# A change to a kernel

A Trainium2 kernel in raw Bass. Each change is traced through the code before it is run; then its result is given, and at the end why.

## The inputs

From the reference program:

~~~python
D_MODEL = 1024
BATCH = 1
SEQ = 256
DEPTH = 2
GRID_W = 64
CTX_LEN = 256
EPS = 1e-6
D_FF = 2816
LRU_WIDTH = 512
LRU_HEADS = 8
LRU_HEAD_DIM = LRU_WIDTH // LRU_HEADS
CONV_WIDTH = 4
CONV_LEFT = 2
RG_C = 8.0
MLP_GROUPS = 4
MLP_GROUP_DIM = 128
MLP_WIDTH = MLP_GROUPS * MLP_GROUP_DIM
CHUNK = 128
ROWS_PER_CHUNK = CHUNK // GRID_W
MIX_WIDTH = LRU_WIDTH + MLP_WIDTH
IN_PROJ_WIDTH = 2 * LRU_WIDTH + 2 * MLP_WIDTH
N_MOD = 9
kernel_name = "hybrid_rglru_chunkmlp_macaron_dit"
_drawn_inputs = setup_inputs
def setup_inputs(seed: int = 0) -> dict:
    key = jax.random.key(seed)
    ks = jax.random.split(key, 32)
    f32 = jnp.float32
    def nrm(k, shape, s):
        return jax.random.normal(k, shape, f32) * s
    def gain(k, shape):
        return 1.0 + 0.02 * jax.random.normal(k, shape, f32)
    u = jax.random.uniform(ks[20], (DEPTH, 2, LRU_WIDTH), f32, minval=0.9, maxval=0.999)
    a0 = u ** (1.0 / RG_C)
    lru_lambda = jnp.log(a0) - jnp.log1p(-a0)
    return {
        "x": nrm(ks[0], (BATCH, SEQ, D_MODEL), 1.0),
        "c": nrm(ks[1], (BATCH, D_MODEL), 1.0),
        "ctx": nrm(ks[2], (BATCH, CTX_LEN, D_MODEL), 1.0),
        "c_ctx": nrm(ks[3], (D_MODEL,), 1.0),
        "w_ada": nrm(ks[4], (DEPTH, D_MODEL, N_MOD * D_MODEL), 0.5 * D_MODEL ** -0.5),
        "b_ada": nrm(ks[5], (DEPTH, N_MOD * D_MODEL), 0.02),
        "ffn1_norm_g": gain(ks[6], (DEPTH, D_MODEL)),
        "ffn1_w_in": nrm(ks[7], (DEPTH, D_MODEL, 2 * D_FF), D_MODEL ** -0.5),
        "ffn1_w_out": nrm(ks[8], (DEPTH, D_FF, D_MODEL), D_FF ** -0.5),
        "mix_norm_g": gain(ks[9], (DEPTH, D_MODEL)),
        "w_in_mix": nrm(ks[10], (DEPTH, D_MODEL, IN_PROJ_WIDTH), D_MODEL ** -0.5),
        "lru_conv_w": nrm(ks[11], (DEPTH, CONV_WIDTH, LRU_WIDTH), CONV_WIDTH ** -0.5),
        "lru_conv_b": nrm(ks[12], (DEPTH, LRU_WIDTH), 0.02),
        "lru_w_r": nrm(ks[13], (DEPTH, 2, LRU_HEADS, LRU_HEAD_DIM, LRU_HEAD_DIM), LRU_HEAD_DIM ** -0.5),
        "lru_b_r": nrm(ks[14], (DEPTH, 2, LRU_WIDTH), 0.02),
        "lru_w_i": nrm(ks[15], (DEPTH, 2, LRU_HEADS, LRU_HEAD_DIM, LRU_HEAD_DIM), LRU_HEAD_DIM ** -0.5),
        "lru_b_i": nrm(ks[16], (DEPTH, 2, LRU_WIDTH), 0.02),
        "lru_lambda": lru_lambda,
        "sgu_norm_g": gain(ks[17], (DEPTH, MLP_WIDTH)),
        "sgu_w": nrm(ks[18], (DEPTH, MLP_GROUPS, CHUNK, CHUNK), CHUNK ** -0.5),
        "sgu_b": nrm(ks[19], (DEPTH, MLP_GROUPS, CHUNK), 0.02),
        "w_out_mix": nrm(ks[21], (DEPTH, MIX_WIDTH, D_MODEL), MIX_WIDTH ** -0.5),
        "ffn2_norm_g": gain(ks[22], (DEPTH, D_MODEL)),
        "ffn2_w_in": nrm(ks[23], (DEPTH, D_MODEL, 2 * D_FF), D_MODEL ** -0.5),
        "ffn2_w_out": nrm(ks[24], (DEPTH, D_FF, D_MODEL), D_FF ** -0.5),
        "final_norm_g": gain(ks[25], (D_MODEL,)),
    }
def setup_inputs(seed=0):
    import zlib
    import numpy as np
    out = dict(_drawn_inputs(seed))
    spreads = {}
    factors = {'ffn1_norm_g': 8.0,
     'mix_norm_g': 3.915,
     'lru_b_r': 37.353,
     'lru_b_i': 32.555,
     'sgu_norm_g': 8.0,
     'sgu_b': 8.0,
     'ffn2_norm_g': 8.0,
     'final_norm_g': 7.949,
     'lru_conv_b': 3.174}
    for name, (base, spread) in spreads.items():
        noise = np.random.default_rng([zlib.crc32(name.encode()), seed]).standard_normal(out[name].shape)
        drawn = base * np.exp(spread * noise) if base else spread * noise
        out[name] = __import__('jax').numpy.asarray(drawn.astype(out[name].dtype))
    for name, factor in factors.items():
        out[name] = (out[name] * factor).astype(out[name].dtype)
    return out
~~~

## The kernel

This version passes the check below. Parts that the changes do not touch are left out, as marked.

~~~python
from contextlib import ExitStack
import numpy as np
import concourse.bass as bass
from concourse import mybir
F32 = mybir.dt.float32
F32R = mybir.dt.float32r
ACT = mybir.ActivationFunctionType
ALU = mybir.AluOpType
AX_X = mybir.AxisListType.X
P = 128
D = 1024
KD = D // P
SEQ = 256
T = 512
DFF = 2816
KF = DFF // P
# ... lines 17 to 21 left out
SLOT = 8 * P
UP_SLOTS = 2 * KF
DOWN_SLOTS = 24
IN_SLOTS = 16
OUT_SLOTS = 8
LAYER_SLOTS = 2 * (UP_SLOTS + DOWN_SLOTS) + IN_SLOTS + OUT_SLOTS
SLOTS = DEPTH * LAYER_SLOTS
# ... lines 29 to 37 stand in the diff
SIDE = 3
SWEEP_LAG = 2
X_PIECES = 4
WARM_UP = 2
SUMS_DIRECT = 2
ADA_RING = 2
OUT_PIECES = (slice(0, 1), slice(1, 3), slice(3, 6))
OUT_LAST = slice(6, 8)
# ... lines 46 to 56 left out
def schedule():
    at, slot, mod, ffn, tile = {}, 0, 0, 0, 0
    for l in range(DEPTH):
        for i, part in enumerate(("ffn0", "mix", "ffn1")):
            n = 3 * l + i
            at["norm", n] = dict(mod=mod)
# ... lines 63 to 67 left out
            else:
                f = int(part[3])
                at[l, "up", f] = dict(slot=slot, mod=mod, ffn=ffn, mods=UP_MODS[l, f], first=RING_FROM)
                slot += UP_SLOTS
                mod += UP_MODS[l, f]
                at[l, "down", f] = dict(slot=slot, mod=mod, ffn=ffn, tile=tile, mods=DOWN_MODS[l, f], first=0)
                slot += DOWN_SLOTS
                mod += DOWN_MODS[l, f]
                ffn += 1
            tile += KD
    assert slot == SLOTS and mod == len(ADA_ORDER)
    return at
AT = schedule()
def build(nc, x_t, params, head_w, ada_w, weights, gate_w, sgu_w, sgu_b, out):
    with ExitStack() as ctx:
        def sb(name, shape, dt=F32, scope=ctx):
            return scope.enter_context(nc.sbuf_tensor(name, shape, dt))
        def sem(name):
            return ctx.enter_context(nc.semaphore(name))
        res = sb("res", [P, KD, T])
        with ExitStack() as down_scope:
            down_acc = [sb(f"down_acc{i}", [P, 2, D], F32, down_scope) for i in range(2)]
        with ExitStack() as end_scope:
            final = sb("final", [P, KD, SEQ], F32, end_scope)
        z_hi = sb("z_hi", [P, KD, T], F32R)
        z_lo = sb("z_lo", [P, KD, T], F32R)
        raw = sb("raw", [P, RING, SLOT])
        w_hi = sb("w_hi", [P, RING, SLOT], F32R)
# ... lines 96 to 103 stand in the diff
        n_shift = sb("n_shift", [P, DEPTH * 3, KD, 2])
        gates = sb("gates", [P, DEPTH * 3, KD, 2])
        par = sb("par", [P, N_PAR])
        c_cols = sb("c_cols", [P, KD, 32])
        ident = sb("ident", [P, P])
        ones = sb("ones", [P, P])
        lam_t = sb("lam_t", [P, 6, DEPTH * 2 * LT])
# ... lines 111 to 122 left out
        with ExitStack() as up_scope:
            sb("up_h_hi", [P, KF - 4, T], F32, up_scope)
            up_acc = [sb("up_acc0", [P, 2, D], F32, up_scope)]
            sb("up_h_lo", [P, KF - 4, T], F32, up_scope)
            up_acc.append(sb("up_acc1", [P, 2, D], F32, up_scope))
# ... lines 128 to 170 left out
        bank = [ctx.enter_context(nc.psum_tensor(f"bank{i}", [P, 512], F32)) for i in range(8)]
        pa, po, p_ada, p_misc = bank[0:4], bank[4:6], bank[6], bank[7]
        x_bank = pa[0:3] + po[1:2]
        def ss_bank(n, s):
            return ((po[0], pa[3]) if n == 0 else (p_misc, po[0]))[s]
        def spread_bank(n, s):
            return ((po[1], pa[3]) if n == 0 else (po[1], p_misc))[s]
# ... lines 178 to 185 stand in the diff
        par_in, out_done, mix_in, bd_in = sem("par_in"), sem("out_done"), sem("mix_in"), sem("bd_in")
        const_ready, cvec_ready = sem("const_ready"), sem("cvec_ready")
        prepped, pool_chain, dve_chain, act_chain = sem("prepped"), sem("pool_chain"), sem("dve_chain"), sem("act_chain")
        silu_ready, hid_ready = sem("silu_ready"), sem("hid_ready")
        hid_hi_ready, hid_lo_ready = sem("hid_hi_ready"), sem("hid_lo_ready")
        res_ready, sq_ready, sqsum_ready = sem("res_ready"), sem("sq_ready"), sem("sqsum_ready")
        lat_done, res_lat_ready, sq_lat_ready = sem("lat_done"), sem("res_lat_ready"), sem("sq_lat_ready")
        total_ready = sem("total_ready")
        ss_done, var_ready, rstd_ready = sem("ss_done"), sem("var_ready"), sem("rstd_ready")
        bcast_done = sem("bcast_done")
        gain_ready, base_gain_ready = sem("gain_ready"), sem("base_gain_ready")
        inverse_ready, again_done = sem("inverse_ready"), sem("again_done")
        final_ready, final_last_ready = sem("final_ready"), sem("final_last_ready")
        zt_ready, z_hi_ready, z_ready = sem("zt_ready"), sem("z_hi_ready"), sem("z_ready")
        copy_ready, xc_ready, gate_mm = sem("copy_ready"), sem("xc_ready"), sem("gate_mm")
        split_hi_ready, split_lo_ready = sem("split_hi_ready"), sem("split_lo_ready")
        ti_ready, exp_ready = sem("ti_ready"), sem("exp_ready")
        sqrt_ready, scan_ready = sem("sqrt_ready"), sem("scan_ready")
        gelu_ready, vvar_ready, vrstd_ready = sem("gelu_ready"), sem("vvar_ready"), sem("vrstd_ready")
        vn_ready, spatial_mm, zz_ready = sem("vn_ready"), sem("spatial_mm"), sem("zz_ready")
        y_ready, y_hi_ready, y_lo_ready = sem("y_ready"), sem("y_hi_ready"), sem("y_lo_ready")
        lam_ready, bd_zero, pad_zero = sem("lam_ready"), sem("bd_zero"), sem("pad_zero")
        block = ctx.enter_context(nc.Block())
        COLS = (slice(0, SEQ), slice(SEQ, T))
        LATENT, CONTEXT, BOTH = (COLS[0], COLS[0]), (COLS[1], COLS[1]), (slice(0, T), slice(0, T))
        ALONE = (COLS[0], slice(LAT0, LAT0 + SEQ))
        def all_of(n_streams):
            return BOTH if n_streams == 2 else ALONE
        def y_of(l):
            return (y_hi_alone, y_lo_alone, COLS[0]) if l == DEPTH - 1 else (y_hi, y_lo, slice(0, T))
        def y_count(l, k):
            return KD * l + Y_ORDER[l].index(k) + 1
# ... lines 218 to 220 left out
        MODS0 = 1
        HID_LO0 = 1
        def dft(n):
            return SEQ if n >= 5 else T
        def gate_banks(l, u):
            return pa[2:4] if l == DEPTH - 1 and u % 2 else [p_ada, p_misc]
        def streams(width):
            return 1 if width == SEQ else 2
        def halves(n):
            return sum(streams(dft(i)) for i in range(n))
# ... lines 231 to 243 stand in the diff
            both = range(streams(dft(n)))
            return [(k, s) for k in range(KD) for s in both] if n == 0 else [(k, s) for s in both for k in range(KD)]
        def z_piece(n, k, s):
            return KD * halves(n) + pieces(n).index((k, s)) + 1
        def split_rows(n):
            return () if n == 0 or streams(dft(n)) == 1 else (6, 7) if n % 3 == 2 else (7,)
        def split_before(n):
# ... lines 251 to 253 left out
        def tail_bank(d, s, n):
            if n % 3 == 2 and d < 2:
                return (p_ada, p_misc)[d]
            if n == 3 * DEPTH - 1 and d in (4, 5):
                return pa[d - 4]
            return po[d % 2] if s == 0 or d not in split_rows(n) else pa[3] if d == KD - 1 else p_ada
        @block.sync
        def _(sp):
            def slot_dma(s, r):
# ... lines 263 to 266 left out
                src = weights[s] if isinstance(s, int) else weights[bass.ds(s, 1)].rearrange("a p n -> p (a n)")
                sp.dma_start(raw[:, r, :], src).then_inc(raw_in[r], 16)
            def piece_dma(at, t):
                row = ring_piece(at, t)
                if row is None:
                    return
                mod, k = row
                u = mod * KD + k
                if u >= ADA_RING:
                    m, kk = divmod(u - ADA_RING, KD)
                    if kk == 0:
                        sp.wait_ge(acc_first, 2 * m + 2)
                    else:
                        sp.wait_ge(acc_done, acc_count(m, kk, 1))
# ... lines 281 to 292 left out
            for i in range(X_PIECES):
                rows = slice(i * KD // X_PIECES, (i + 1) * KD // X_PIECES)
                sp.dma_start(res[:, rows, :], x_t[:, rows, :]).then_inc(x_in[i], 16)
# ... lines 296 to 303 left out
            for l in range(DEPTH):
                for f in range(2):
                    up, down = AT[l, "up", f], AT[l, "down", f]
                    if l == DEPTH - 1 and f == 1:
                        run(stage(up["slot"]), UP_SLOTS // 4, 0)
                        run(stage(down["slot"]), DOWN_SLOTS // 4, 2)
                        continue
                    for t in range(UP_SLOTS):
                        piece_dma(up, t + ADA_RING)
                        piece_dma(down, t + ADA_RING - UP_SLOTS)
                        slot_dma(up["slot"] + 8 + t, t % RING)
                    for t in range(DOWN_SLOTS):
                        piece_dma(down, t + ADA_RING)
                        slot_dma(down["slot"] + 8 + t, t % RING)
                        if f == 0 and t == KD * down["mods"]:
                            sp.wait_ge(acc_done, acc_count(down["mod"] + down["mods"] - 1, KD - 1, 1))
                            for a in range(2):
                                sp.dma_start(bd[64 * a:64 * a + 64, :, 64 * a:64 * a + 64], gate_w[l, a]).then_inc(bd_in, 16)
                    if f == 0:
                        sp.wait_ge(slot_done, down["slot"] + DOWN_SLOTS)
                        sp.dma_start(ws[:], sgu_w[l]).then_inc(mix_in, 16)
                        sp.dma_start(bs[:], sgu_b[l].partition_broadcast(P)).then_inc(mix_in, 16)
                        body = stage(AT[l, "in"]["slot"])
                        run(body, IN_SLOTS // 4, 0)
                        sp.wait_ge(slot_done, AT[l, "out"]["slot"])
# ... lines 329 to 332 left out
            def out_dma(rows):
                sp.dma_start(out[:, rows, :], final[:, rows, :]).then_inc(out_done, 16)
            for i, rows in enumerate(OUT_PIECES):
                sp.wait_ge(final_ready, i + 1)
                out_dma(rows)
# ... lines 338 to 341 left out
        def _(pe):
            def product(bank, blk, r, x_hi, x_lo, k, part, start, stop, ahead=None):
                c = slice(blk * P, (blk + 1) * P)
                to, at = part
                high, low = (w_hi[:, r, c], w_lo[:, r, c]) if ahead is None else (ahead_hi[ahead][:, c], ahead_lo[ahead][:, c])
                for i, (w, x) in enumerate(((high, x_hi), (high, x_lo), (low, x_hi))):
# ... lines 348 to 366 stand in the diff
                    mm = pe.matmul(dst[:, j:j + 1], scr[:, src, m * P:(m + 1) * P], ones[:, 0:1],
                                   start=start and j == 0, stop=stop, skip_group_check=True)
                return mm
            def spread(dst, s):
                for j in range(2):
                    m = 2 * s + j
# ... lines 373 to 406 left out
            def norm(n):
# ... lines 408 to 414 left out
            def head_unit(b):
# ... lines 416 to 419 left out
                for k in range(KD):
                    for j in range(4):
                        m = pe.matmul((p_ada, p_misc)[b % 2][32 * j:32 * j + 32, 0:64], c_cols[:, k, :], w[:, k, :, j, :],
                                      start=(k == 0), stop=(k == KD - 1), tile_position=(0, 32 * j))
                m.then_inc(head_mm, 1)
            def first_slots(n, base, banks):
# ... lines 426 to 452 left out
                def row(k, s, slots):
                    c = slice(k * P, (k + 1) * P)
# ... lines 455 to 470 left out
                if not both:
                    z = row_cols(n, 0)
                    pe.wait_ge(hi_ready, base + 3)
                    for k in range(KD):
                        row(k, 0, (0, 1))
                        c = slice(k * P, (k + 1) * P)
                        for x in (z_hi, z_lo):
                            pe.matmul(banks[2][:, COLS[0]], w_hi[:, 2, c], x[:, k, z], start=(k == 0 and x is z_hi),
# ... lines 479 to 498 left out
            def up_stage(l, f):
                at = AT[l, "up", f]
# ... lines 501 to 508 left out
                    for k in range(KD):
                        m = product(pa[q], k, q, z_hi, z_lo, k, part, k == 0, k == KD - 1)
                    m.then_inc(slot_done, 1)
                pe.wait_ge(hid_ready, HID0 + at["ffn"] * KF)
                first_slots(n, at["slot"], pa[0:SIDE])
                for p in range(SIDE, 4):
                    slot(0, p)
# ... lines 516 to 522 stand in the diff
                            slot(i, p)
            def down_stage(l, f):
                at = AT[l, "down", f]
                n = 3 * l + 2 * f + 1
                ss = range(streams(dft(n - 1)))
                def row(d, dd):
                    for part, n_blk in enumerate((8, 8, 6)):
                        q = 3 * dd + part
                        pe.wait_ge(lo_ready, at["slot"] + 1 + (d - dd) * 3 + q)
                        if part == 0:
                            pe.wait_ge(res_ready, HID0 - 1 + at["tile"] + d)
                        for b in range(n_blk):
                            k = 8 * part + b
                            if dd == 0 and k in (0, KF - 2, KF - 1):
# ... lines 537 to 544 stand in the diff
                    pe.wait_ge(res_ready, HID0 - 1 + at["tile"] + d)
                    for s in ss:
                        for k in range(KF):
                            m = product(tail_bank(d, s, n), k % 8, (q + k // 8) % RING, h_hi, h_lo, k, (LATENT, CONTEXT)[s],
                                        k == 0, k == KF - 1)
                            if s == 0 and k == KF - 1:
                                m.then_inc(lat_done, 1)
# ... lines 552 to 557 left out
                if len(ss) == 2:
# ... lines 559 to 561 left out
                else:
# ... lines 563 to 565 left out
                    norm(n)
            def in_stage(l):
                at = AT[l, "in"]
# ... lines 569 to 573 left out
                for q in range(SIDE, IN_SLOTS):
# ... lines 575 to 582 left out
                    if kind == 1:
                        for kk in range(2):
                            k = 2 * t + kk
                            c = slice(kk * 512, kk * 512 + 512)
                            for m_ in range(wl // P):
                                tk = slice(m_ * P, m_ * P + P)
# ... lines 589 to 595 left out
                            m = product(dst, k, q % 4, z_hi, z_lo, k, part, k == 0, k == KD - 1)
                    m.then_inc(slot_done, 1)
                    if GATE_LAG <= q < GATE_LAG + 8:
                        u = q - GATE_LAG
                        t_, d_ = u // 2, u % 2
                        pe.wait_ge(xc_ready, 4 * l + t_ + 1)
                        if u == 0:
# ... lines 603 to 609 stand in the diff
                            pe.wait_ge(ti_ready, 8 * l + u - sets + 1)
                        if l == 0:
                            pe.wait_ge(split_lo_ready, LT + t_ + 1)
                        for kind_, dst in enumerate(gate_banks(l, u)):
                            b = kind_ * 8 + d_ * 4 + t_
                            if l == 0:
                                for i, (w, x) in enumerate(((bd_high, xc_high), (bd_high, xc_low), (bd_low, xc_high))):
# ... lines 617 to 620 left out
                    for g in {12: (0, 1), 13: (2,), 14: (3,)}.get(q, ()):
# ... lines 622 to 625 left out
                        dst = (p_ada, p_misc, po[0], po[1])[g]
# ... lines 627 to 630 left out
            def out_stage(l):
                at = AT[l, "out"]
                n = 3 * l + 2
                ss = range(streams(SEQ if l == DEPTH - 1 else T))
                high, low, cols = y_of(l)
                order = Y_ORDER[l]
                def block(d, k):
                    ahead = d - 4 if l == DEPTH - 1 and 4 <= d < 7 else None
                    return product(tail_bank(d, 0, n), k, d % RING, high, low, k, (cols, cols), k == order[0], k == order[-1], ahead)
# ... lines 640 to 668 left out
                def rows_by_stream():
                    pe.wait_ge(lo_ready, at["slot"] + KD)
                    for s in ss:
# ... lines 672 to 699 left out
                else:
                    norm(n)
            pe.wait_ge(const_ready, 1)
            throwaway(WARM_UP, p_ada, T)
            throwaway(2 * WARM_UP, p_ada)
            for d in range(SUMS_DIRECT):
                first_sums(d)
            throwaway(WARM_UP, p_ada, T)
            throwaway(3 * WARM_UP, p_ada)
# ... lines 709 to 722 left out
        def _(act):
            def split_hi(s, r):
# ... lines 725 to 728 left out
                act.activation(w_hi[:, r, :], raw[:, r, :], ACT.Copy).then_inc(hi_ready, 1)
# ... lines 730 to 739 left out
            def square_half(d, n, s):
                if s == 0:
                    act.wait_ge(sqsum_ready, pool_sums(n - 1) + d - 2)
                    act.wait_ge(res_lat_ready, split_before(n) + split_rows(n).index(d) + 1)
# ... lines 744 to 747 left out
            def by_gain(d):
                g = C_GAIN + 3 * DEPTH * KD + d
                act.activation(res[:, d, 0:SEQ], res[:, d, 0:SEQ], ACT.Copy, scale=par[:, g:g + 1]).then_inc(gain_ready, 1)
            def root(n):
                act.wait_ge(ss_done, halves(n) + 1)
                act.activation(tok[:, 0:2], ss_bank(n, 0)[:, 0:2], ACT.Sqrt, bias=eps, scale=1.0 / D).then_inc(var_ready, 1)
            def norm(n, base):
                if n == 3 * DEPTH:
                    root(n)
                    act.wait_ge(again_done, 1)
                    act.activation(inverse, pa[0][:, 0:SEQ], ACT.Copy).then_inc(inverse_ready, 1)
# ... lines 759 to 796 left out
                    z_high(k, 0)
                weight(3)
                for k in range(KD):
                    z_high(k, 1)
            def ring_acts(at, t):
                row = ring_piece(at, t)
                if row is not None and row[1] == 0:
# ... lines 804 to 813 stand in the diff
                for t in range(UP_SLOTS):
                    q, jj = t % 4, t // 2
                    j = at["ffn"] * KF + jj
                    act.wait_ge(slot_done, at["slot"] + t + 1)
                    split_hi(at["slot"] + t + 4, q)
                    if q % 2 == 0:
                        act.activation(scr[:, q // 2, 0:w], pa[q][:, 0:w], ACT.Silu).then_inc(silu_ready, 1)
                    else:
                        act.wait_ge(hid_ready, HID0 + 1 + j)
                        act.activation(h_hi[:, jj, all_of(streams(w))[1]], scr[:, 2, 0:w], ACT.Copy).then_inc(hid_hi_ready, 1)
                    ring_acts(at, t)
            def down_stage(l, f):
                at = AT[l, "down", f]
# ... lines 827 to 840 left out
                norm(n, at["slot"] + DOWN_SLOTS)
            def gate_hi(t):
# ... lines 843 to 845 left out
                act.activation(xc_high[:, t % 2, :], xc[:, t, :], ACT.Copy).then_inc(split_hi_ready, 1)
            def weight_ahead(slot, i):
# ... lines 848 to 850 left out
                act.activation(ahead_hi[i][:], raw[:, i, :], ACT.Copy).then_inc(hi_ready, 1)
            def in_stage(l):
                at = AT[l, "in"]
                wl = SEQ if l == DEPTH - 1 else T
                ns = wl // SEQ
                if l == 0:
                    act.wait_ge(bd_in, 32)
                    act.wait_ge(bd_zero, 1)
                    for t in range(LT):
                        act.activation(bd_high[:, t::LT, :], bd[:, t::LT, :], ACT.Copy).then_inc(split_hi_ready, 1)
                for q in range(IN_SLOTS):
                    act.wait_ge(slot_done, at["slot"] + q + 1)
                    kind, t = q // 4, q % 4
                    if kind == 0:
# ... lines 865 to 869 left out
                        act.activation(xpad[:, t % 2, :, 2:2 + SEQ], x_bank[t].rearrange("p (s n) -> p s n", s=2),
                                       ACT.Copy).then_inc(copy_ready, 1)
                    if kind == 2:
                        act.activation(gl[:, t, 0:wl], po[t % 2][:, 0:wl], ACT.Copy).then_inc(copy_ready, 1)
# ... lines 874 to 876 left out
                    if l == 0 and q in GATE_HIGH_AT[1:]:
                        gate_hi(GATE_HIGH_AT.index(q))
# ... lines 879 to 914 left out
                    rows = {13: (0, 1, 2), 15: (4, 5, 6, 7, 3)} if l == DEPTH - 1 else {13: range(4), 14: (4, 5), 15: (6, 7)}
                    for k in rows.get(q, ()):
                        if l == DEPTH - 1 and k == 3:
                            act.wait_ge(spatial_mm, 4 * (l + 1))
                            for i in range(3):
                                weight_ahead(AT[l, "out"]["slot"] + 4 + i, i)
                        act.wait_ge(y_ready, y_count(l, k))
                        src = y_lru if k < 4 else y_sgu
                        high, _, cols = y_of(l)
                        act.activation(high[:, k, cols], src[:, k % 4, 0:wl], ACT.Copy).then_inc(y_hi_ready, 1)
            def out_stage(l):
                at = AT[l, "out"]
                n = 3 * l + 2
                if l == DEPTH - 1:
# ... lines 929 to 945 left out
                    norm(n, after)
# ... lines 947 to 954 left out
                norm(n, at["slot"] + OUT_SLOTS)
# ... lines 956 to 965 left out
            norm(0, 0)
# ... lines 967 to 974 left out
        def _(dve):
            chain = [0]
            def link(ins):
                chain[0] += 1
                ins.then_inc(dve_chain, 1)
                dve.wait_ge(dve_chain, chain[0])
            def split_lo(s, r):
                if isinstance(s, int) and s >= SLOTS:
# ... lines 983 to 993 stand in the diff
                m = dve.scalar_tensor_tensor(res[:, d, COLS[s]], tail_bank(d, s, n)[:, COLS[s]], gates[:, n - 1, d, s:s + 1],
                                             res[:, d, COLS[s]], ALU.mult, ALU.add)
                if ready is not None:
                    m.then_inc(ready, 1)
            def add_square(n, d):
                w = dft(n)
# ... lines 1000 to 1002 left out
                dve.tensor_tensor(scr[:, 2, 0:w], scr[:, 2, 0:w], scr[:, d % 2, 0:w], ALU.add).then_inc(sqsum_ready, 1)
# ... lines 1004 to 1008 left out
            def norm(n, base):
                w = dft(n)
                if n == 0:
                    first = SUMS_DIRECT
                    for d in range(first + 1, KD):
                        dve.wait_ge(sq_ready, d + 1)
                        if d > first + 1:
                            dve.wait_ge(head_sum, d - first - 1)
                        dve.tensor_tensor(scr[:, 2, :], head_sq[:, first, :] if d == first + 1 else scr[:, 2, :], head_sq[:, d, :],
                                          ALU.add).then_inc(head_sum, 1)
                def variance(s):
                    dve.wait_ge(ss_done, halves(n) + s + 1)
                    dve.tensor_scalar(tok[:, 2 * s:2 * s + 2], ss_bank(n, s)[:, 0:2], 1.0 / D, EPS,
                                      ALU.mult, ALU.add).then_inc(var_ready, 1)
                def total(s):
                    rows = split_rows(n)
                    dve.wait_ge(sqsum_ready, pool_sums(n))
                    for i, d in enumerate(rows):
                        dve.wait_ge(sq_ready if s else sq_lat_ready, KD * n + d + 1 if s else split_before(n) + i + 1)
                        m = dve.tensor_tensor(scr[:, 2, COLS[s]], scr[:, 2, COLS[s]], scr[:, d % 2, COLS[s]], ALU.add)
                        if d == rows[-1]:
# ... lines 1030 to 1032 left out
                for i, d in enumerate(split_rows(n)):
# ... lines 1034 to 1052 left out
                if n == 3 * DEPTH:
                    dve.wait_ge(bcast_done, halves(n) + 1)
                    for rows in OUT_PIECES:
                        dve.wait_ge(gain_ready, rows.stop)
                        dve.tensor_tensor(final[:, rows, :], res[:, rows, 0:w],
                                          spread_bank(n, 0)[:, 0:w].unsqueeze(1).to_broadcast([P, rows.stop - rows.start, w]),
# ... lines 1059 to 1067 left out
                def z_low(k, s):
                    dve.wait_ge(z_hi_ready, z_piece(n, k, s))
                    dve.scalar_tensor_tensor(z_lo[:, k, row_cols(n, s)], scr[:, k % 3, COLS[s]], n_shift[:, n, k, s:s + 1],
                                             z_hi[:, k, row_cols(n, s)].bitcast(F32), ALU.add, ALU.subtract).then_inc(z_ready, 1)
                def head_turn(b):
                    dve.wait_ge(head_mm, b + 1)
                    dve.transpose(ada_turned[:, 0:2, :].rearrange("p b r -> p (b r)"),
                                  (p_ada, p_misc)[b % 2][:, 0:64]).then_inc(head_turned, 1)
# ... lines 1076 to 1078 left out
                    dve.tensor_tensor(n_shift[:, 0, b, :], ada_turned[:, 0, 0:2], par[:, C_BADA + b:C_BADA + b + 1].to_broadcast([P, 2]),
                                      ALU.add)
                    m = dve.scalar_tensor_tensor(n_gain[:, 0, b, :], ada_turned[:, 1, 0:2], par[:, C_GAIN + b:C_GAIN + b + 1],
                                                 base_gain[:, b:b + 1].to_broadcast([P, 2]), ALU.mult, ALU.add)
                    if b == KD - 1:
                        m.then_inc(mods_ready, MODS0)
                        dve.wait_ge(mods_ready, MODS0)
# ... lines 1086 to 1121 left out
            def ring_adds(at, t):
                row = ring_piece(at, t)
                if row is None or row[1] == 0:
                    return
                mod, k = row
                u = mod * KD + k
                acc = acc_of(at, mod)
                dve.wait_ge(ada_in[u % ADA_RING], 16 * (u // ADA_RING + 1))
                for st in range(2):
                    if k == 1:
                        dve.wait_ge(acc_first, 2 * mod + st + 1)
                    else:
                        dve.wait_ge(acc_done, acc_count(mod, k - 1, st))
# ... lines 1135 to 1144 stand in the diff
                def slot(i, p):
                    q = p % 4
                    s = at["slot"] + i * 4 + p
                    dve.wait_ge(slot_done, s + 1)
                    if q % 2 == 1:
                        jj = i * 2 + p // 2
                        j = at["ffn"] * KF + jj
# ... lines 1152 to 1155 left out
                    if q % 2 == 1:
                        dve.wait_ge(hid_hi_ready, j + 1)
                        hid = slice(jj, jj + 1) if isinstance(jj, int) else bass.ds(jj, 1)
# ... lines 1159 to 1161 left out
                for t in range(UP_SLOTS):
# ... lines 1163 to 1167 left out
            def down_stage(l, f):
                at = AT[l, "down", f]
# ... lines 1170 to 1178 left out
                norm(n, at["slot"] + DOWN_SLOTS)
            def conv(l, t):
# ... lines 1181 to 1185 left out
                for k in (0, 1, 3):
                    m = dve.scalar_tensor_tensor(o, xpad[:, t % 2, :, k:k + SEQ], par[:, c + k * LT:c + k * LT + 1], o,
                                                 ALU.mult, ALU.add)
# ... lines 1189 to 1195 left out
            def coefficients(l, u):
                r = u % 4
                dve.wait_ge(ti_ready, 8 * l + u + 1)
                link(dve.scalar_tensor_tensor(l_bx[:, r, :], l_bx[:, r, :], 1.0, xc[:, u // 2, :], ALU.add, ALU.mult))
                dve.wait_ge(exp_ready, 8 * l + u + 1)
                dve.wait_ge(act_chain, 2 * (8 * l + u) + 2)
                link(dve.scalar_tensor_tensor(l_q[:, r, :], l_a[:, r, :], 1.0, l_bx[:, r, :], ALU.add, ALU.mult))
            def scans(l, t):
                for d in range(2):
# ... lines 1205 to 1208 left out
                    if d == 0:
                        link(dve.tensor_tensor_scan(l_bx[:, r, SEQ:T], l_a[:, r, SEQ:T], l_q[:, r, SEQ:T], 0.0,
                                                    ALU.mult, ALU.add))
                        dve.tensor_tensor_scan(l_bx[:, r, 0:SEQ], l_a[:, r, 0:SEQ], l_q[:, r, 0:SEQ],
                                               l_bx[:, r, T - 1:T], ALU.mult, ALU.add)
                    else:
                        link(dve.tensor_tensor_scan(l_bx[:, r, ::-1], l_a[:, r, ::-1], l_q[:, r, ::-1], 0.0,
                                                    ALU.mult, ALU.add))
                r0 = (2 * t) % 4
                wl = SEQ if l == DEPTH - 1 else T
                dve.tensor_tensor(y_lru[:, t, 0:wl], l_bx[:, r0, 0:wl], l_bx[:, r0 + 1, 0:wl], ALU.add).then_inc(scan_ready, 1)
            def spatial_gate(l, g, wl):
                m4 = wl // P
                dve.wait_ge(spatial_mm, 4 * l + g + 1)
                src = (p_ada, p_misc, po[0], po[1])[g][:, 0:wl].rearrange("p (m j) -> p m j", j=P)
# ... lines 1224 to 1227 left out
                dve.scalar_tensor_tensor(o, src, par[:, c:c + 1], bs[:, g, :].unsqueeze(1).to_broadcast([P, m4, P]),
                                         ALU.mult, ALU.add).then_inc(zz_ready, 1)
# ... lines 1230 to 1238 left out
            def y_low(l, k, wl):
                src = y_lru if k < 4 else y_sgu
                high, low, cols = y_of(l)
                dve.wait_ge(y_hi_ready, y_count(l, k))
                dve.tensor_tensor(low[:, k, cols], src[:, k % 4, 0:wl], high[:, k, cols].bitcast(F32),
# ... lines 1244 to 1247 left out
            def tail(l, wl):
                base = AT[l, "in"]["slot"]
# ... lines 1250 to 1301 left out
            def in_stage(l):
                at = AT[l, "in"]
# ... lines 1304 to 1310 left out
                for q in range(12):
# ... lines 1312 to 1318 left out
                    if l == 0 and q in GATE_LOW_AT:
                        gate_lo(GATE_LOW_AT.index(q))
# ... lines 1321 to 1336 left out
            def out_stage(l):
                at = AT[l, "out"]
                n = 3 * l + 2
                if l == DEPTH - 1:
# ... lines 1341 to 1356 left out
                    norm(n, after)
# ... lines 1358 to 1363 left out
                norm(n, at["slot"] + OUT_SLOTS)
# ... lines 1365 to 1369 left out
            def softplus():
                dve.wait_ge(lam_ready, 2)
                link(dve.tensor_scalar(lam_t[:, 2, :], lam_t[:, 1, :], 2.0, None, ALU.add))
# ... lines 1373 to 1376 left out
                for c in range(15, 1, -2):
                    link(dve.scalar_tensor_tensor(lam_t[:, 3, :], lam_t[:, 3, :], 1.0 / c, lam_t[:, 2, :], ALU.add, ALU.mult))
                link(dve.scalar_tensor_tensor(lam_t[:, 3, :], lam_t[:, 3, :], 1.0, lam_t[:, 1, :], ALU.add, ALU.mult))
                link(dve.tensor_scalar(lam_t[:, 0, :], lam, -1.0, 0.0, ALU.mult, ALU.max))
                link(dve.scalar_tensor_tensor(lam_t[:, 3, :], lam_t[:, 3, :], 2.0, lam_t[:, 0, :], ALU.mult, ALU.add))
# ... lines 1382 to 1389 left out
            norm(0, 0)
# ... lines 1391 to 1398 left out
        def _(pool):
            chain = [0]
            def link(ins):
                chain[0] += 1
                ins.then_inc(pool_chain, 1)
                pool.wait_ge(pool_chain, chain[0])
            def bias_of(l, m):
                c = C_BADA + (l * NMOD + m) * KD
                return par[:, c:c + KD].unsqueeze(2).to_broadcast([P, KD, 2])
# ... lines 1408 to 1414 stand in the diff
                link(pool.tensor_scalar(n_gain[:, n, :, :], n_gain[:, n, :, :], 1.0, None, ALU.add))
                g = C_GAIN + n * KD
                pool.tensor_tensor(n_gain[:, n, :, :], n_gain[:, n, :, :],
                                   par[:, g:g + KD].unsqueeze(2).to_broadcast([P, KD, 2]), ALU.mult).then_inc(prepped, 1)
# ... lines 1419 to 1436 stand in the diff
                    pool.tensor_tensor(final[:, OUT_LAST, :], res[:, OUT_LAST, 0:w],
                                       inverse.unsqueeze(1).to_broadcast([P, OUT_LAST.stop - OUT_LAST.start, w]),
                                       ALU.mult).then_inc(final_last_ready, 1)
                    return
                if n == 0:
                    pool.wait_ge(var_ready, 2)
                    pool.tensor_tensor(tokr[:], tok[:], mhalf[:, 0:4], ALU.pow).then_inc(rstd_ready, 2)
                    return
                for s in range(streams(w) if n < 3 * DEPTH - 1 else 0):
                    m = slice(2 * s, 2 * s + 2)
                    pool.wait_ge(var_ready, halves(n) + s + 1)
                    pool.tensor_tensor(tokr[:, m], tok[:, m], mhalf[:, m], ALU.pow).then_inc(rstd_ready, 1)
            def in_stage(l):
                m4 = (SEQ if l == DEPTH - 1 else T) // P
                pool.wait_ge(vvar_ready, l + 1)
                link(pool.tensor_scalar(tok[:, 0:m4], bn2[:, 0:m4, 1], EPS, None, ALU.add))
# ... lines 1453 to 1455 left out
            def zero_blocks(l):
                pool.wait_ge(slot_done, AT[l, "in"]["slot"])
                pool.memset(xpad[:, :, :, 0:2], 0.0)
                pool.memset(xpad[:, :, :, 2 + SEQ:3 + SEQ], 0.0).then_inc(pad_zero, 1)
                pool.wait_ge(pad_zero, l + 1)
                link(pool.memset(bd[0:64, :, 64:P], 0.0))
                pool.memset(bd[64:P, :, 0:64], 0.0).then_inc(bd_zero, 1)
# ... lines 1463 to 1472 stand in the diff
            link(pool.tensor_scalar(base_gain[:], par[:, C_BADA + KD:C_BADA + 2 * KD], 1.0, None, ALU.add))
# ... lines 1474 to 1487 stand in the diff
                norm(3 * l + 3)
def _weight_stream(w_in, w_out, w_in_mix, w_out_mix):
    parts = []
    def columns(w):
        n = w.shape[1] // P
        return w.reshape(KD, P, n, P).transpose(2, 1, 0, 3).reshape(n, P, SLOT)
    for f in range(2):
        up = w_in[f].reshape(KD, P, 2, KF, P).transpose(3, 2, 1, 0, 4).reshape(UP_SLOTS, P, SLOT)
        down = np.zeros((KD, P, 24, P), w_out[f].dtype)
        down[:, :, :KF] = w_out[f].reshape(KF, P, KD, P).transpose(2, 1, 0, 3)
        down = down.reshape(KD, P, 3, SLOT).transpose(0, 2, 1, 3).reshape(DOWN_SLOTS, P, SLOT)
        parts += [up, down]
# ... lines 1500 to 1508 left out
def kernel(**inputs):
# ... lines 1510 to 1520 left out
    head_w = t["w_ada"][0, :, :2 * D].reshape(KD, P, 2, KD, P).transpose(3, 1, 0, 2, 4).reshape(KD, P, KD * 2 * P)
    ada_w = np.stack([t["w_ada"][l, :, m * D:(m + 1) * D] for l, m in ADA_ORDER])
# ... lines 1523 to 1527 left out
    arrays = {
        "x_t": x_t, "params": params, "head_w": head_w, "ada_w": ada_w.reshape(len(ADA_ORDER) * KD, P, D), "weights": weights,
# ... lines 1530 to 1537 left out
    return got.transpose(2, 1, 0).reshape(1, SEQ, D)
~~~

## The check

Each version is built for the chip and then run in the instruction-level simulator with its race detector on. The run must end, and the outputs must be finite and agree with the reference within bounds. A version can fail by a data race, a semaphore race, a deadlock, NaN or inf, wrong values, a read of memory that it has not written, or a refusal by the build. The simulator fills memory that was never written with NaN and refuses most reads of bytes that still belong to an earlier tile. The race detector takes semaphore waits and drains, with what follows from them, as order. Queue order serves between TensorE's matmuls and transposes, except in the row-tile case below; on another engine it does not order a compute instruction's write after an earlier compute instruction's read, whatever the distance. It also counts as data races, when nothing orders them, two engines on one PSUM bank and 32-partition quadrant, reads included; two matmuls from different row tiles of one tiling mode into one bank and quadrant; and two Pool instructions in which different Q7 cores both read or both write the same 16 partitions, the cores being counted from each operand's start partition. A wait on an engine's compute instruction covers its earlier compute instructions. Most reads of SBUF or PSUM bytes last written under another tensor's name are refused, padding included.

## Change 1, to the kernel above

~~~diff
--- before.py
+++ after.py
@@ -29,9 +29,12 @@
 ADA_ORDER = [(0, 2), (0, 3), (0, 4), (0, 5), (0, 6), (0, 7), (0, 8), (1, 0), (1, 1), (1, 2),
              (1, 3), (1, 4), (1, 5), (1, 6), (1, 7), (1, 8)]
 assert sorted(ADA_ORDER) == [(l, m) for l in range(DEPTH) for m in range(NMOD)][2:]
-UP_MODS = {(0, 0): 4, (0, 1): 4, (1, 0): 4, (1, 1): 0}
-DOWN_MODS = {(0, 0): 2, (0, 1): 1, (1, 0): 1, (1, 1): 0}
+UP_MODS = {(0, 0): 4, (0, 1): 3, (1, 0): 3, (1, 1): 0}
+DOWN_MODS = {(0, 0): 2, (0, 1): 2, (1, 0): 2, (1, 1): 0}
 RING_FROM = 4
+TURN_LAG = 10
+TURN_BY = UP_SLOTS - 7
+FOLD_AT = (1, 4)
 GATE_LAG = 3
 GATE_HIGH_AT = (1, 2, 5, 7)
 GATE_LOW_AT = (0, 1, 5, 7)
@@ -96,8 +99,8 @@
         w_lo = sb("w_lo", [P, RING, SLOT], F32R)
         ada_raw = sb("ada_raw", [P, ADA_RING, D])
         bd = ada_raw.rearrange("p r (b c) -> p (r b) c", c=P)
-        sel = sb("sel", [P, 2, 32])
         ada_turned = sb("ada_turned", [P, 2 * KD, 32])
+        ada_sums = sb("ada_sums", [P, 2, 2 * KD])
         scr = sb("scr", [P, 3, T])
         mods = sb("mods", [P, DEPTH * NMOD * KD, 2])
         n_gain = sb("n_gain", [P, DEPTH * 3, KD, 2])
@@ -178,8 +181,9 @@
         raw_in = [sem(f"raw_in{i}") for i in range(RING)]
         ada_in = [sem(f"ada_in{i}") for i in range(ADA_RING)]
         hi_ready, lo_ready, slot_done = sem("hi_ready"), sem("lo_ready"), sem("slot_done")
-        acc_first, acc_done, acc_read = sem("acc_first"), sem("acc_done"), sem("acc_read")
-        turned, mods_ready = sem("turned"), sem("mods_ready")
+        acc_first, acc_done = sem("acc_first"), sem("acc_done")
+        halves_folded, quarters_folded = sem("halves_folded"), sem("quarters_folded")
+        turned, summed, mods_ready = sem("turned"), sem("summed"), sem("mods_ready")
         head_in = [sem(f"head_in{i}") for i in range(KD)]
         head_sum, head_mm, head_turned = sem("head_sum"), sem("head_mm"), sem("head_turned")
         x_in = [sem(f"x_in{i}") for i in range(X_PIECES)]
@@ -231,13 +235,16 @@
         def ring_piece(at, t):
             m, k = divmod(t - at["first"], KD)
             return (at["mod"] + m, k) if 0 <= m < at["mods"] else None
-        def ring_full(at, t):
-            m, k = divmod(t - at["first"], KD)
-            if k or not 1 <= m <= at["mods"] or (m % 2 and m < at["mods"]):
-                return ()
-            return range(at["mod"] + (m - 1) // 2 * 2, at["mod"] + m)
+        def turn_of(at, t):
+            for m in range(at["mods"]):
+                if t == min(at["first"] + KD * m + TURN_LAG, TURN_BY):
+                    return at["mod"] + m
+            return None
         def acc_count(mod, k, st):
             return mod * 2 * (KD - 1) + (k - 1) * 2 + st + 1
+        def quarter(g):
+            first = (g % 2) * D + (g // 2) * 512
+            return slice(first, first + 512)
         def acc_of(at, mod):
             return (down_acc if at["first"] == 0 else up_acc)[(mod - at["mod"]) % 2]
         def pieces(n):
@@ -348,19 +355,6 @@
                     m = pe.matmul(bank[:, to], w, x[:, k, at], start=start and i == 0,
                                   stop=stop and i == 2, skip_group_check=True)
                 return m
-            def ring_sum(at, t):
-                full = ring_full(at, t)
-                if not full:
-                    return
-                pe.wait_ge(mods_ready, MODS0 + full[0])
-                pe.wait_ge(acc_done, acc_count(full[-1], KD - 1, 1))
-                for i, mod in enumerate(full):
-                    w = acc_of(at, mod).rearrange("p s (b j i) -> p s b j i", b=KD, j=4)
-                    for st in range(2):
-                        for j in range(4):
-                            m = pe.matmul(p_ada[32 * j:32 * j + 32, i * 256:i * 256 + 256], sel[:, st, :], w[:, st, :, j, :],
-                                          start=(st == 0), stop=(st == 1), tile_position=(0, 32 * j))
-                m.then_inc(acc_read, len(full))
             def sums(dst, src, s, start, stop):
                 for j in range(2):
                     m = 2 * s + j
@@ -516,7 +510,6 @@
                 if at["mods"]:
                     for t in range(4, UP_SLOTS):
                         slot(t // 4, t % 4)
-                        ring_sum(at, t)
                 else:
                     with pe.Fori(1, UP_SLOTS // 4) as i:
                         for p in range(4):
@@ -537,8 +530,6 @@
                                 pe.wait_ge(hid_lo_ready, HID_LO0 + at["ffn"] * KF + max(k + 1, KF - 2))
                             m = product(po[dd % 2], b, q % RING, h_hi, h_lo, k, all_of(len(ss)), k == 0, k == KF - 1)
                         m.then_inc(slot_done, 1)
-                        if len(ss) == 2:
-                            ring_sum(at, q)
                 def row_by_stream(d):
                     q = 3 * d
                     pe.wait_ge(lo_ready, at["slot"] + q + 3)
@@ -603,7 +594,6 @@
                             pe.wait_ge(mix_in, 32 * (l + 1))
                             pe.wait_ge(bd_in, 32 * (l + 1))
                             pe.wait_ge(bd_zero, l + 1)
-                            pe.wait_ge(mods_ready, MODS0 + AT["norm", n]["mod"])
                         if u == 1 and sets == 2:
                             pe.wait_ge(copy_ready, 8 * l + 3)
                         if u >= sets:
@@ -804,10 +794,19 @@
                     mod = row[0]
                     act.wait_ge(ada_in[0], 16 * (mod * KD // ADA_RING + 1))
                     if mod >= 2:
-                        act.wait_ge(acc_read, mod - 1)
+                        act.wait_ge(turned, 4 * (mod - 1))
                     for st in range(2):
                         act.activation(acc_of(at, mod)[:, st, :], ada_raw[:, 0, :], ACT.Copy,
                                        scale=c_cols[:, 0, st:st + 1]).then_inc(acc_first, 1)
+                mod = turn_of(at, t - 1)
+                if mod is not None:
+                    act.wait_ge(summed, mod + 1)
+                    src = ada_sums[:, mod % 2, :].rearrange("p (b j) -> p b j", j=4)
+                    for g in range(4):
+                        rows = slice(mod * KD + 4 * (g // 2), mod * KD + 4 * (g // 2) + 4)
+                        for j in range(4):
+                            act.activation(mods[32 * j:32 * j + 32, rows, g % 2], src[32 * g:32 * g + 32, :, j],
+                                           ACT.Copy).then_inc(mods_ready, 1)
             def up_stage(l, f):
                 at = AT[l, "up", f]
                 w = dft(3 * l + 2 * f)
@@ -983,11 +982,16 @@
                     return
                 dve.wait_ge(hi_ready, s + 1)
                 dve.tensor_tensor(w_lo[:, r, :], raw[:, r, :], w_hi[:, r, :].bitcast(F32), ALU.subtract).then_inc(lo_ready, 1)
-            def ada_turn(mod, n):
-                dve.wait_ge(mods_ready, MODS0 + mod)
-                dve.transpose(ada_turned[:, 0:n * KD, :].rearrange("p b r -> p (b r)"), p_ada[:, 0:n * 256]).then_inc(turned, n)
-                dve.wait_ge(turned, mod + n)
-                dve.tensor_copy(mods[:, mod * KD:(mod + n) * KD, :], ada_turned[:, 0:n * KD, 0:2]).then_inc(mods_ready, n)
+            def ada_turn(at, mod):
+                acc = acc_of(at, mod).rearrange("p s n -> p (s n)")
+                dve.wait_ge(quarters_folded, 64 * (mod + 1))
+                for g in range(4):
+                    own = slice(32 * g, 32 * g + 32)
+                    dve.transpose(ada_turned[own, :, :].rearrange("p b r -> p (b r)"), acc[own, quarter(g)]).then_inc(turned, 1)
+                dve.wait_ge(turned, 4 * (mod + 1))
+                if mod >= 2:
+                    dve.wait_ge(mods_ready, MODS0 + 16 * (mod - 1))
+                dve.tensor_reduce(ada_sums[:, mod % 2, :], ada_turned[:], AX_X, ALU.add).then_inc(summed, 1)
             def residual(n, d, s, ready):
                 if d == 0 and s == 0:
                     dve.wait_ge(prepped, 2 * n - 1)
@@ -1135,10 +1139,9 @@
                     dve.scalar_tensor_tensor(acc[:, st, :], ada_raw[:, u % ADA_RING, :], c_cols[:, k, st:st + 1],
                                              acc[:, st, :], ALU.mult, ALU.add).then_inc(acc_done, 1)
             def ring_turn(at, t):
-                full = ring_full(at, t - 1)
-                if full:
-                    dve.wait_ge(acc_read, full[-1] + 1)
-                    ada_turn(full[0], len(full))
+                mod = turn_of(at, t)
+                if mod is not None:
+                    ada_turn(at, mod)
             def up_stage(l, f):
                 at = AT[l, "up", f]
                 w = dft(3 * l + 2 * f)
@@ -1408,7 +1411,7 @@
             def prep_norm(l, i):
                 n = 3 * l + i
                 at = [ADA_ORDER.index((l, 3 * i + j)) for j in range(2)]
-                pool.wait_ge(mods_ready, MODS0 + max(at) + 1)
+                pool.wait_ge(mods_ready, MODS0 + 16 * (max(at) + 1))
                 a, b = at[0] * KD, at[1] * KD
                 pool.tensor_tensor(n_shift[:, n, :, :], mods[:, a:a + KD, :], bias_of(l, 3 * i), ALU.add)
                 link(pool.tensor_tensor(n_gain[:, n, :, :], mods[:, b:b + KD, :], bias_of(l, 3 * i + 1), ALU.add))
@@ -1419,18 +1422,32 @@
             def prep_gate(l, i):
                 n = 3 * l + i
                 at = ADA_ORDER.index((l, 3 * i + 2))
-                pool.wait_ge(mods_ready, MODS0 + at + 1)
+                pool.wait_ge(mods_ready, MODS0 + 16 * (at + 1))
                 a = at * KD
                 link(pool.tensor_tensor(gates[:, n, :, :], mods[:, a:a + KD, :], bias_of(l, 3 * i + 2), ALU.add))
                 pool.tensor_scalar(gates[:, n, :, :], gates[:, n, :, :], 1.0 if i == 1 else 0.5, None,
                                    ALU.mult).then_inc(prepped, 1)
+            def fold(at, mod):
+                acc = acc_of(at, mod)
+                low, high = slice(0, 64), slice(64, P)
+                pool.wait_ge(acc_done, acc_count(mod, KD - 1, 1))
+                pool.dma_start(acc[low, :, 0:512], acc[high, :, 0:512], accum_op=ALU.add).then_inc(halves_folded, 16)
+                pool.dma_start(acc[high, :, 512:D], acc[low, :, 512:D], accum_op=ALU.add).then_inc(halves_folded, 16)
+                pool.wait_ge(halves_folded, 32 * (mod + 1))
+                acc = acc.rearrange("p s n -> p (s n)")
+                for g in range(4):
+                    own, other = slice(32 * g, 32 * g + 32), slice(32 * (g ^ 1), 32 * (g ^ 1) + 32)
+                    pool.dma_start(acc[own, quarter(g)], acc[other, quarter(g)], accum_op=ALU.add).then_inc(quarters_folded, 16)
             def norm(n):
                 w = dft(n)
+                down = AT[(n - 1) // 3, "down", (n - 1) % 3 // 2] if n % 3 != 2 and n else None
                 for d in range(1, 1 + pool_sums(n) - pool_sums(n - 1) if n not in (0, 3 * DEPTH - 1) else 1):
                     pool.wait_ge(sq_ready, KD * n + d + 1)
                     if d > 1:
                         pool.wait_ge(sqsum_ready, pool_sums(n - 1) + d - 1)
                     pool.tensor_tensor(scr[:, 2, 0:w], scr[:, 2, 0:w], scr[:, d % 2, 0:w], ALU.add).then_inc(sqsum_ready, 1)
+                    if down is not None and d in FOLD_AT[:down["mods"]]:
+                        fold(down, down["mod"] + FOLD_AT.index(d))
                 if n == 3 * DEPTH:
                     pool.wait_ge(gain_ready, OUT_LAST.stop)
                     pool.wait_ge(inverse_ready, 1)
@@ -1463,10 +1480,7 @@
                 pool.wait_ge(bd_zero, l + 1)
             pool.memset(c_cols[:], 0.0)
             pool.memset(ones[:], 1.0)
-            pool.memset(sel[:], 0.0)
             link(pool.memset(ident[:], 0.0))
-            for s in range(2):
-                pool.memset(sel[:, s, s:s + 1], 1.0)
             pool.affine_select(out=ident[:], in_=ident[:], compare_op=ALU.not_equal, fill=1.0, base=0,
                                pattern=[[-1, P]], channel_multiplier=1).then_inc(const_ready, 1)
             pool.wait_ge(par_in, 16)
@@ -1474,14 +1488,22 @@
             pool.tensor_tensor(base_gain[:], base_gain[:], par[:, C_GAIN:C_GAIN + KD], ALU.mult).then_inc(base_gain_ready, 1)
             norm(0)
             for l in range(DEPTH):
+                up = AT[l, "up", 0]
+                for m in range(3):
+                    fold(up, up["mod"] + m)
                 prep_gate(l, 0)
                 prep_norm(l, 1)
+                for m in range(3, up["mods"]):
+                    fold(up, up["mod"] + m)
                 norm(3 * l + 1)
                 zero_blocks(l)
                 prep_gate(l, 1)
                 prep_norm(l, 2)
                 in_stage(l)
                 norm(3 * l + 2)
+                up = AT[l, "up", 1]
+                for m in range(up["mods"]):
+                    fold(up, up["mod"] + m)
                 prep_gate(l, 2)
                 if l == 0:
                     prep_norm(1, 0)
~~~

### Trace

1. Hunks in order.
- Constants: `UP_MODS` 4,3,3,0; `DOWN_MODS` 2,2,2,0; new `TURN_LAG`=10, `TURN_BY`=37, `FOLD_AT`=(1,4).
- SBUF: `sel` removed, `ada_sums` [128,2,16] added.
- Semaphores: `acc_read` removed; `halves_folded`, `quarters_folded`, `summed` added.
- `ring_full` replaced by `turn_of`; `quarter(g)` added.
- PE: `ring_sum`, its two calls, and the `mods_ready` wait in `in_stage` removed.
- ACT `ring_acts`: waits on `turned`; 16 copies `ada_sums` to `mods`, each incrementing `mods_ready`.
- DVE `ada_turn`: four transposes out of `acc`, one `tensor_reduce`; `ring_turn` uses `turn_of`.
- Pool: `mods_ready` waits scaled by 16; `fold` with six accumulating DMAs, called in `norm` and the main loop; `sel` memsets removed.

2. Mod numbering. Sum 4+2+3+2+3+2 = 16 = len(`ADA_ORDER`), so the assert holds. up(0,0): mods 0-3; down(0,0): 4-5; up(0,1): 6-8; down(0,1): 9-10; up(1,0): 11-13; down(1,0): 14-15.

3. When is each mod turned? Up stages, `first`=4: `min(4+8m+10, 37)` gives t=14, 22, 30, 37 for m=0..3. The pieces of mod m occupy t=4+8m..11+8m, so mod 0 ends at 11 and mod 3 at 35; each turn follows its last add. Down stages, `first`=0: t=10 and 18, pieces 0-7 and 8-15. Whether the DVE and ACT down stages reach t=18 stands in left-out lines.

4. Values of the fold. After the first DMA, the low half holds columns 0:512 summed over p and p+64, for both streams. After the second, the high half holds columns 512:1024. `quarter(0)`=0:512 (stream 0, low columns), `quarter(1)`=1024:1536 (stream 1, low), `quarter(2)`=512:1024 (stream 0, high), `quarter(3)`=1536:2048. g=0 adds partitions 32-63 into 0-31, both in the low half, which is valid; g=2 adds 96-127 into 64-95 on high columns, also valid. The transpose of quadrant g gives [32,16 blocks,32]; the reduce over r leaves column (g//2)*512 + b*32 + c at partition 32g+c. With b = 4b'+j, the column is (4(g//2)+b')*128 + 32j + c, which is `mods[32j+c, mod*8+4(g//2)+b', g%2]`, as the ACT copy writes. The arithmetic agrees.

5. Are the DMAs legal and disjoint? The Trainium skill, DMA: Bandwidth & Descriptors, gives accumulation to the GpSimd queue only, which is where they are issued. The two half DMAs touch disjoint columns; the four quarter DMAs touch disjoint `quarter(g)` ranges. The quarter DMAs follow `pool.wait_ge(halves_folded, 32 * (mod + 1))`, the full count, and no later half DMA is issued before it, since the next fold stands behind that wait on the Pool queue. That wait is exact.

6. Is `dve.wait_ge(quarters_folded, 64 * (mod + 1))` exact? Pool never waits on `quarters_folded`. Fold mod+1 begins with `acc_done >= acc_count(mod+1, 7, 1)`. Up stage: mod 0 turns at DVE t=14, mod 1's last add is at DVE t=19, after the wait for 64. So fold 1's DMAs follow that wait through `acc_done`. Mod 2 turns at 30, mod 3 completes at 35: ordered. Down: mod 4 turns at t=10, mod 5 completes at t=15: ordered provided the DVE keeps t order. Across stages, mod 3 turns at 37, before mod 4's adds. No foreign increment can meet this wait.

7. Reuse of `acc`. ACT's first write of mod waits `turned >= 4*(mod-1)`, the four transposes of mod-2. mod 2: ACT t=20, needs 4, given at DVE t=14. mod 3: t=28, needs 8, at t=22. Those transposes follow all fold DMAs of that buffer. For mod 4 in `down_acc[0]` the wait is 12, given at t=30. No cycle arises.

8. Reuse of `ada_turned`. In `ada_turn(mod)` the `tensor_reduce` reads `ada_turned[:]` and increments `summed`. In `ada_turn(mod+1)` the transposes write it after only the `quarters_folded` wait; the `mods_ready` wait comes later and refers to mod-1. Is the write ordered after the earlier read? DVE never waits on `summed`, and the check grants no queue order for it. A wait on a later DVE instruction would cover it: fold(mod+1) waits `acc_done` for DVE adds at t=19, issued after the reduce at t=14. That wait covers earlier DVE instructions, and the chain Pool wait, DMAs, `quarters_folded`, DVE wait closes it. The same holds for 22/27, 30/35 and down 10/15. The `head_turn` reads are covered likewise through `acc_done` of mod 0.

9. `ada_sums` slot mod%2. The reduce of mod waits `mods_ready >= 1+16(mod-1)`, all ACT copies of mod-2. ACT reads after `summed >= mod+1`. `mods_ready` gets its first increment from DVE in `norm(0)`, long before ACT's. Pool waits: `prep_gate(0,0)` needs 17 (ACT t=15), `prep_norm(0,1)` needs 49 (ACT t=31); fold 3 follows and needs only t=35. `prep_norm(1,0)` needs mods 7, 8, turned at 22, 30 of up(0,1). These close.

10. Deadlock in the down folds? `fold(down, 4)` comes after Pool's d=1 sum, which waits `sq_ready >= 8n+2`: row 1 finished, near slot t=5-6. DVE's turn at t=10 needs it; rows 0-1 do not depend on t=10. Fold 5 at d=4 waits `acc_done` from DVE t=15, and `sq_ready` of row 4 near t=14-15; Pool's d=5 sum is needed for later squares and sums only. DVE's turn at 18 then has it. `pool_sums` is left out, with `split_rows`=(7,) for n=1, 3, 4. No cycle appears in the printed lines.

11. Aliasing of `down_acc`. `bd` views `ada_raw`, unchanged. `down_acc` and `final` are allocated in scopes that close at once, so their bytes are shared with the tensor allocated next, `z_hi` (16 KiB for both accumulators, equal to `z_hi`). The last reader of `down_acc[1]` is now DVE's transpose at t=18, and DMA writers precede it. `z_hi` is written by ACT in `norm(n)`; ACT's copies at t=19 wait `summed`, covering the transposes, and come before `norm` on the ACT queue. Closed if `ring_acts` runs at t=19, which is left out.

12. Aliasing of `up_acc`. `up_acc0` lies after 18 rows of `up_h_hi`, so over hidden rows 18-21, written at jj=18 by ACT at t=37 (`h_hi[:, jj]`), before `ring_acts(at, 37)`. `up_acc0` last serves mod 2, read at DVE t=30; ACT waits `summed` at t=31: ordered. `up_acc1` lies over `h_lo` rows 18-21, written by DVE at t=37. Mod 3 sits in `up_acc1` and turns at `TURN_BY`=37. If `ring_turn(at, 37)` comes after `slot` at t=37, the `h_lo` write of row 18 would precede the transposes. The loop body is left out; the old turn also sat at t=37 (`ring_full(at, 36)`), but read `p_ada`, so it gives no evidence. If the turn is first, the `turned` wait orders the later write. The exact overlap depends on left-out allocations.

13. Removed PE wait. `mods_ready` in `in_stage` guarded `p_ada` against DVE's transpose out of it. That read is gone; `p_ada` is no longer used by the ring. The wait guarded nothing else printed.

14. ACT copies: 32 partitions, starts at multiples of 32, element-aligned fp32. Sixteen writes are disjoint by j, g. On Pool, `link(pool.memset(ident...))` still precedes `affine_select`, and `c_cols`, `ones` stay covered by `const_ready`.

15. Weighing. No printed line gives a certain fault. The riskiest printed access is the rewrite of `ada_turned`, closed by `pool.wait_ge(acc_done, ...)` in `fold` and `dve.wait_ge(quarters_folded, ...)`. The open risks are the order at t=37 over `up_acc1`, the left-out down loops, and the builder's handling of SBUF-to-SBUF accumulating DMAs. The forecast is a pass, with moderate confidence.

Verdict before the run: it passes the check (chance of passing: 62 in 100).

### Result

The version passed the check. It also gave the right result on a Trainium2 chip.

## Why change 1 passed

A near version failed with a data race:

~~~text
RaceCondition: Serialization hazard (Pool instruction with Q7 core 0 reading SBUF partitions 32-47 then Pool instruction with Q7 core 2 reading SBUF partitions 32-47): the earlier instruction is Pool instruction #70 and engine Pool is only synchronized with Pool instructions through #34 when the current instruction issues; two Q7 cores both reading, or both writing, the same 16 SBUF partitions at the same time can corrupt data and hang the Pool engine (seen on trn2 hardware). Make the Pool engine wait for the earlier instruction's completion before it issues the current one.
Earlier instruction:
[cut]
~~~

From that version to this one (the hunks that bear on the fault; 3 others are left out):

~~~diff
--- before.py
+++ after.py
@@ -799,4 +799,13 @@
                         act.activation(acc_of(at, mod)[:, st, :], ada_raw[:, 0, :], ACT.Copy,
                                        scale=c_cols[:, 0, st:st + 1]).then_inc(acc_first, 1)
+                mod = turn_of(at, t - 1)
+                if mod is not None:
+                    act.wait_ge(summed, mod + 1)
+                    src = ada_sums[:, mod % 2, :].rearrange("p (b j) -> p b j", j=4)
+                    for g in range(4):
+                        rows = slice(mod * KD + 4 * (g // 2), mod * KD + 4 * (g // 2) + 4)
+                        for j in range(4):
+                            act.activation(mods[32 * j:32 * j + 32, rows, g % 2], src[32 * g:32 * g + 32, :, j],
+                                           ACT.Copy).then_inc(mods_ready, 1)
             def up_stage(l, f):
                 at = AT[l, "up", f]
@@ -1430,14 +1439,4 @@
                     own, other = slice(32 * g, 32 * g + 32), slice(32 * (g ^ 1), 32 * (g ^ 1) + 32)
                     pool.dma_start(acc[own, quarter(g)], acc[other, quarter(g)], accum_op=ALU.add).then_inc(quarters_folded, 16)
-            def spread_mods(mod):
-                pool.wait_ge(summed, mod + 1)
-                at = ada_sums[:, mod % 2, :].rearrange("p (b j) -> p b j", j=4)
-                for g in range(4):
-                    rows = slice(mod * KD + 4 * (g // 2), mod * KD + 4 * (g // 2) + 4)
-                    for j in range(4):
-                        pool.tensor_copy(mods[32 * j:32 * j + 32, rows, g % 2], at[32 * g:32 * g + 32, :, j]).then_inc(mods_ready, 1)
-            def ring_mod(at, mod):
-                fold(at, mod)
-                spread_mods(mod)
             def norm(n):
                 w = dft(n)
~~~

The change moves the partition sum of the modulation rows off TensorE, onto accumulating DMAs, DVE transposes and a reduce. The easiest place to break is the last hop, sixteen copies from `ada_sums` into `mods` across quadrants.

The near version ran them as `pool.tensor_copy` in `spread_mods`, with no wait between them. The message gives the rule: two Q7 cores that both read the same 16 partitions need a wait between the instructions. A Pool instruction counts its cores from the operand's start partition. A copy whose source starts at 32 (g=1) therefore reads partitions 32-47 with core 0, while a 128-partition Pool instruction such as `prep_gate`'s read of `mods` uses core 2 there. The message does not name the pair.

This version issues the copies as `act.activation(mods[32 * j:32 * j + 32, rows, g % 2], ...)` on ScalarE. Among the printed lines, no Pool compute instruction then reads from a shifted start. Among the waits that order the hop:
- `act.wait_ge(summed, mod + 1)` comes before the reads.
- `pool.wait_ge(mods_ready, MODS0 + 16 * (at + 1))` comes before Pool reads `mods` in `prep_gate`.
- `dve.wait_ge(mods_ready, MODS0 + 16 * (mod - 1))` comes before a slot of `ada_sums` is reused.

The trace in hindsight. The forecast was right. Steps 8, 9 and 14 decided it: the `acc_done` chain, the `summed` and `mods_ready` waits, and the disjoint ACT copies. The trace did not note that keeping those copies off Pool avoids the Q7 hazard. Steps 3, 10, 11 and 12 rested on left-out lines, and step 13 looked only at printed ones. The pass settles, for the check, the order at t=37 over `up_acc1`, the down-stage turns and the build's acceptance of SBUF-to-SBUF accumulating DMAs. The chip run also gave the right result.

To carry over. When a change adds copies that move data between 32-partition quadrants, check which engine runs them. On Pool, count the Q7 cores from each operand's start partition and look for a wait or an explicit drain against every earlier Pool instruction, neighbouring or not, in which another core also reads, or also writes, the same 16 partitions.
